# A change to a kernel

A Trainium2 kernel in raw Bass. Each change is traced through the code before it is run; then its result is given, and at the end why.

## The inputs

From the reference program:

~~~python
D_MODEL = 1024
BATCH = 1
SEQ = 1024
DEPTH = 1
GRID_W = 64
CTX_LEN = 256
MLA_HEADS = 8
QK_NOPE = 128
QK_ROPE = 64
V_DIM = 128
Q_LORA = 384
KV_LORA = 256
ROPE_BASE = 10000.0
ROPE_PAIRS = QK_ROPE // 4
Q_BLOCK = 128
ATTN_SCALE = (QK_NOPE + QK_ROPE) ** -0.5
MLA_WIDTH = MLA_HEADS * V_DIM
ML_HEADS = 4
ML_INNER = 1024
ML_HEAD_DIM = ML_INNER // ML_HEADS
QKV_BLOCK = 4
QKV_NBLK = ML_INNER // QKV_BLOCK
CONV_W = 5
CHUNK = 128
N_EXPERTS = 16
EXPERT_FF = 1024
CAP_FACTOR = 2
EPS = 1e-6
IN_SIZES = (Q_LORA, KV_LORA, QK_ROPE, ML_INNER, ML_INNER, D_MODEL, D_MODEL)
IN_DIM = Q_LORA + KV_LORA + QK_ROPE + 2 * ML_INNER + 2 * D_MODEL
DEPTH_2 = 2
D_MIX = D_MODEL
W_F = D_MIX // 4
W_ATT = D_MIX // 4
W_CONV = D_MIX // 4
W_POOL = D_MIX // 4
HEAD_DIM = 64
N_HEADS = W_ATT // HEAD_DIM
N_KV_HEADS = N_HEADS // 2
GQA = N_HEADS // N_KV_HEADS
KV_DIM = N_KV_HEADS * HEAD_DIM
ATT_SCALE = HEAD_DIM ** -0.5
ROPE_FREQS = HEAD_DIM // 4
ROPE_THETA = 10000.0
F_HEADS = 4
def setup_inputs(seed=0):
    out = dict(first_inputs(seed))
    for name, value in second_inputs(seed + 1).items():
        if name != "x":
            out[name + "_2"] = value
    return out
def setup_inputs(seed=0):
    import zlib
    import numpy as np
    out = dict(_drawn_inputs(seed))
    spreads = {}
    factors = {'ctx': 5.923,
     'c_ctx': 4.805,
     'b_mod': 3.984,
     'norm1': 8.0,
     'q_norm': 8.0,
     'w_uq': 4.228,
     'kv_norm': 8.0,
     'conv_b': 8.0,
     'ml_norm': 8.0,
     'ml_skip': 8.0,
     'norm2': 8.0,
     'final_norm': 2.93,
     'ctx_2': 8.0,
     'c_ctx_2': 6.458,
     'b_mod_2': 2.769,
     'q_gain_2': 23.506,
     'k_gain_2': 23.594,
     'conv_b_2': 42.648,
     'pool_scale_2': 10.571}
    for name, (base, spread) in spreads.items():
        noise = np.random.default_rng([zlib.crc32(name.encode()), seed]).standard_normal(out[name].shape)
        drawn = base * np.exp(spread * noise) if base else spread * noise
        out[name] = __import__('jax').numpy.asarray(drawn.astype(out[name].dtype))
    for name, factor in factors.items():
        out[name] = (out[name] * factor).astype(out[name].dtype)
    return out
~~~

## The kernel

This version passes the check below. Parts that the changes do not touch are left out, as marked.

~~~python
from contextlib import ExitStack
import numpy as np
import concourse.bass as bass
from concourse import mybir
F32 = mybir.dt.float32
FR = mybir.dt.float32r
I32 = mybir.dt.int32
U32 = mybir.dt.uint32
ALU = mybir.AluOpType
ACT = mybir.ActivationFunctionType
AX = mybir.AxisListType
ds = bass.ds
P = 128
# ... lines 14 to 16 left out
N_LAT, N_CTX = 1024, 256
N_ALL = N_CTX + N_LAT
LT, CT = N_LAT // P, N_CTX // P
NT = LT + CT
EPS = 1e-6
LAT_CHUNKS = [(256, 512), (768, 512)]
ALL_CHUNKS = LAT_CHUNKS + [(0, 256)]
# ... lines 24 to 37 left out
H2, KVH, HD = 4, 2, 64
# ... lines 39 to 55 left out
    inv = (10000.0 ** (-np.arange(16, dtype=f) / f(16))).astype(f)
# ... lines 57 to 86 left out
    def sb(self, name, shape, dt=F32, side=None):
        return self.enter_context(self.nc.sbuf_tensor(f"{self.tag}_{name}", shape, dt, side=side))
    def ps(self, name, shape, dt=F32):
        return self.enter_context(self.nc.psum_tensor(f"{self.tag}_{name}", shape, dt))
    def sem(self, name):
        self.sems.append(self.nc.alloc_semaphore(f"{self.tag}_{name}"))
        return self.sems[-1]
# ... lines 94 to 100 left out
        self.eng, self.sem, self.n, self.base = eng, sem, 0, 0
# ... lines 102 to 105 left out
def accumulate(nc, out, pairs):
    last = len(pairs) - 1
    for n, (lhsT, rhs) in enumerate(pairs):
        mm = nc.tensor.matmul(out, lhsT, rhs, start=n == 0, stop=n == last)
    return mm
# ... lines 111 to 122 left out
def spread(ap, parts=P):
    return bass.AP(tensor=ap.tensor, offset=ap.offset, ap=[[0, parts]] + [list(x) for x in ap.ap])
def modulation(nc, g):
    io = g.io
# ... lines 127 to 129 left out
        raw = ph.sb("raw", [P, 2, P])
# ... lines 131 to 139 left out
        total, var, root, inv = (ph.sb(n, [P, NT]) for n in ("total", "var", "root", "inv"))
# ... lines 141 to 161 left out
            def _(pool):
                pool.memset(raw[:], 0.0).then_inc(zero, 1)
                pool.memset(g.ones[:], 1.0)
                pool.memset(g.pick[:], 0.0).then_inc(zero, 1)
                pool.wait_ge(zero, 2)
                pool.memset(g.pick[:, 32:33], 1.0).then_inc(picked, 1)
# ... lines 168 to 327 left out
        for n, (src, t) in enumerate(self.pairs):
# ... lines 329 to 348 left out
        for n, (_, col) in enumerate(self.tiles):
# ... lines 350 to 357 left out
        for n, (s, _) in enumerate(self.tiles):
# ... lines 359 to 389 left out
        self.total = ph.sb("total", [P, NT, 2])
        self.var, self.root, self.inv = (ph.sb(n, [P, 2, 2]) for n in ("var", "root", "inv"))
# ... lines 392 to 531 left out
    for i, (name, _) in enumerate(FIRST):
# ... lines 533 to 547 left out
        for side in range(2):
# ... lines 549 to 557 left out
    src, at, _ = MOD_BLOCKS[n]
# ... lines 559 to 563 left out
def project_first(nc, g):
    io = g.io
    KH = KD // 2
    n_out = W_PAD - 2 * PAD
    with Phase(nc, "in") as ph:
        raw, raw_in = g.raw, g.raw_in
# ... lines 570 to 613 left out
        with nc.Block() as block:
# ... lines 615 to 684 left out
            def _(pe):
# ... lines 686 to 729 left out
                def gates(t):
                    pe.wait_ge(xc_done, t + 1)
                    for c, (c0, cn) in enumerate(ALL_CHUNKS):
                        a = padded(c0 // P)
                        out = gacc[32 * c:32 * c + 16, 0:cn]
                        nc.tensor.matmul(out, g.wg2[:, t, :], xc[:, c0:c0 + cn], start=t == 0, stop=False,
                                         skip_group_check=True)
                        mm = nc.tensor.matmul(out, g.wg2[:, KD + t, :], xm[:, a:a + cn], start=False, stop=t == KD - 1,
                                              skip_group_check=True)
# ... lines 739 to 978 left out
def attention(nc, g):
    io = g.io
    with Phase(nc, "att") as ph:
# ... lines 982 to 984 left out
        kh, klo = ph.sb("kh", [P, 2, N_ALL], FR), ph.sb("klo", [P, 2, N_ALL], FR)
# ... lines 986 to 990 left out
        pT = ph.sb("pT", [P, 2, NT, P])
# ... lines 992 to 995 left out
        sc = ph.ps("sc", [P, 2, 3, BANK])
        tb = ph.ps("tb", [P, 2, BANK])
        wt_in = ph.sem("wt_in")
        full = [ph.sem(f"full{b}") for b in range(2)]
        free = [ph.sem(f"free{b}") for b in range(2)]
        high, sum_ready, qp_high, qp_ready = ph.sem("high"), ph.sem("sum_ready"), ph.sem("qp_high"), ph.sem("qp_ready")
        cos_done = ph.sem("cos_done")
        scored, maxed, bias_ready, exped = ph.sem("scored"), ph.sem("maxed"), ph.sem("bias_ready"), ph.sem("exped")
        inv_ready, p_ready = ph.sem("inv_ready"), ph.sem("p_ready")
        p_turned = ph.sem("p_turned")
        cs_in, y_out, y_gated = ph.sem("cs_in"), ph.sem("y_out"), ph.sem("y_gated")
        x_skip, x_gated, y_mul = ph.sem("x_skip"), ph.sem("x_gated"), ph.sem("y_mul")
        sm_in = [ph.sem(f"sm_in{j}") for j in range(2)]
        ROPE_USE, NOPE_USE, ROT_USE, KEY_USE, VAL_USE, PROJ, TURN = 0, 2, 4, 6, 9, 12, 3
        USES = PROJ + TURN * LT
        LAG = 2
        GROUPS = [(0, 4), (4, 4), (8, 2)]
# ... lines 1013 to 1036 left out
        with nc.Block() as block:
            @block.sync
            def _(sp):
                def load(head, j, first):
# ... lines 1041 to 1077 left out
            def _(pe):
# ... lines 1079 to 1120 left out
                def turn(head, t, c, more=None):
                    def make(b):
                        t0, tn = GROUPS[c]
# ... lines 1124 to 1133 left out
                def output(t, j):
                    return lambda b: accumulate(nc, tb[:, b, 2 * P:3 * P], [
                        (v[:, j, k, :], pT[:, t % 2, k, :]) for k in range(NT)])
# ... lines 1137 to 1166 left out
            def _(act):
# ... lines 1168 to 1196 left out
                def copy_turned(head, t, c):
                    t0, tn = GROUPS[c]
                    b, earlier = turn_use(head, t, c)
                    act.wait_ge(full[b], earlier + 1)
                    act.activation(pT[:, t % 2, t0:t0 + tn, :].rearrange("p t d -> p (t d)"),
                                   tb[:, b, 0:tn * P], ACT.Copy).then_inc(free[b], 1)
# ... lines 1203 to 1218 left out
            def _(dve):
# ... lines 1220 to 1234 left out
                def low(head, n, order, lo, hi):
# ... lines 1236 to 1255 left out
                def copy_output(b, head, t):
                    return dve.tensor_copy(g.yT[:, ds(head, 1), t * P:(t + 1) * P].rearrange("p o n -> p (o n)"),
                                           tb[:, b, 2 * P:3 * P])
                def copy_last(head, t, first=False):
                    t0, tn = GROUPS[TURN - 1]
# ... lines 1261 to 1290 left out
HALF = 64
def head_inputs(sp, g, head):
    two = slice(2 * head, 2 * head + 2)
# ... lines 1294 to 1296 left out
def gate_rows(nc, g):
    io = g.io
    with Phase(nc, "gro") as ph:
# ... lines 1300 to 1302 left out
        ends, ms = ph.sb("ends", [P, 2]), ph.sb("ms", [P, 1])
# ... lines 1304 to 1319 left out
        with nc.Block() as block:
            @block.sync
            def _(sp):
                for s in range(2):
                    sp.dma_start(rowb[:, s, :], rows(g.modrow[s])[48:96]).then_inc(back_in, 16)
                head_inputs(sp, g, 0)
                for q, sem in ((0, row_ready), (1, wi_done)):
                    sp.wait_ge(sem, 1)
                    for d in range(2):
                        sp.dma_start(g.rows_dram[q, d].rearrange("c h t -> (c h) t"), rowx[lat_rows(d), q, :]).then_inc(rows_out, 16)
                sp.wait_ge(rows_out, 64)
            @block.gpsimd
            def _(pool):
                pool.memset(cat[:], 0.0).then_inc(cleared, 1)
                pool.memset(start[:], 0.0).then_inc(cleared, 1)
# ... lines 1335 to 1369 left out
            def _(dve):
                step = Steps(dve, dve_step)
                forth, turn = slice(0, HALF), slice(HALF, P)
# ... lines 1373 to 1424 left out
def mlstm(nc, g):
    io = g.io
    with Phase(nc, "mls") as ph:
# ... lines 1428 to 1447 left out
        full = [ph.sem(f"full{b}") for b in range(2)]
# ... lines 1449 to 1465 left out
        def projections():
# ... lines 1467 to 1472 left out
            def tokens(q, dst):
                for c in range(0, NT, 2):
                    parts = []
# ... lines 1476 to 1490 left out
        with nc.Block() as block:
# ... lines 1492 to 1547 left out
            def _(pe):
# ... lines 1549 to 1569 left out
                def output(head, m):
                    u, d, c = step_of(m)
                    gm = head * NO + m
                    pe.wait_ge(p_ready, gm + 1)
                    pe.wait_ge(ct_done, head * NU + 2 * (u - 1) + d + 1)
                    if gm >= 2:
                        pe.wait_ge(h_out, gm - 1)
                    tile = slice(c * P, (c + 1) * P)
                    accumulate(nc, H[:, d, 0:DH + 1], [(pm[:, gm % 4, :], v[:, CT + c, :])] + [
                        (qw[:, d, t, tile], ct[:, u % 2, d, t, :]) for t in range(2)]).then_inc(h_full, 1)
# ... lines 1580 to 1595 left out
            def _(act):
# ... lines 1597 to 1616 left out
                def leave(head, m):
# ... lines 1618 to 1704 left out
    io = g.io
# ... lines 1706 to 1711 left out
def readout(nc, g):
    with Phase(nc, "rdo") as ph:
# ... lines 1714 to 1719 left out
        by_pool = [t for t in range(KD) if t % 2 == 0]
        with nc.Block() as block:
            @block.sync
            def _(sp):
                for t in range(KD):
                    sp.dma_start(s1[:, t, :], g.s1_dram[t]).then_inc(s1_in[t], 16)
                merge_operands(sp, g)
            @block.gpsimd
            def _(pool):
                for t in by_pool:
                    pool.wait_ge(gated, t + 1)
                    pool.tensor_tensor(hn[:, t, :], hn[:, t, :], g.yT[:, t, :], ALU.add).then_inc(pooled, 1)
            @block.tensor
            def _(pe):
                for t in range(KD):
                    if t >= 4:
                        pe.wait_ge(gated, t - 3)
                    for c in range(LT):
                        if t == 0:
                            pe.wait_ge(odd if c % 2 else even, c // 2 + 1)
                        mm = pe.transpose(tp[:, t % 4, c // 4, (c % 4) * P:(c % 4 + 1) * P],
                                          g.hs[:, c, t * P:(t + 1) * P], g.ident[:])
                    mm.then_inc(turned, 1)
            @block.scalar
            def _(act):
                act.wait_ge(var_done, 1)
                act.activation(ss[:], ss[:], ACT.Sqrt).then_inc(root_done, 1)
                act.wait_ge(inv_done, 1)
                for c in range(1, LT, 2):
                    for h in range(ML_HEADS):
                        cols = slice(h * DH, (h + 1) * DH)
                        ins = act.activation(g.hs[:, c, cols], g.hs[:, c, cols], ACT.Copy, scale=ss[:, c, h:h + 1])
                    ins.then_inc(odd, 1)
# ... lines 1753 to 1770 left out
def merge(nc, g):
    io = g.io
    with Phase(nc, "mrg") as ph:
        mT, w, wr, g1, a2, b2, n2, loaded = g.hn, g.w_out, g.wr, g.g1, g.a2, g.b2, g.n2, g.merge_in
# ... lines 1775 to 1786 left out
        at = ph.ps("at", [P, BANK])
# ... lines 1788 to 1791 left out
        h2_done, turned, h2t_done, logits, nmax, exped, aff, aff_t, aff_c, dve_step = (ph.sem(n) for n in (
# ... lines 1793 to 1796 left out
            def _(sp):
                for n in range(LT):
                    if n >= 2:
                        sp.wait_ge(stored[n % 2], 32 * (n // 2))
                    sp.dma_start(x[:, n % 2, :], io["x"][n * P:(n + 1) * P, :]).then_inc(x_in[n % 2], 16)
            @block.gpsimd
            def _(pool):
                pool.memset(g.affT[:], 0.0).then_inc(aff_clear, 1)
                for n in range(LT):
                    pool.wait_ge(h2_done, n + 1)
                    pool.dma_start(g.x1[n * P:(n + 1) * P, :], x[:, n % 2, :]).then_inc(stored[n % 2], 16)
                    pool.dma_start(g.h2[n * P:(n + 1) * P, :], h2[:, n % 2, :]).then_inc(stored[n % 2], 16)
                for j in range(2):
                    pool.wait_ge(stored[j], 16 * LT)
# ... lines 1811 to 1934 left out
def expert_units():
    units = [("w_e_gate", 0), ("w_e_up", 0)]
# ... lines 1937 to 1943 left out
    src = g.io[name][e].rearrange("(u k p) n -> u p k n", p=P, k=2)
# ... lines 1945 to 1954 left out
        both = ph.sb("both", [P, 4, N_EXP])
# ... lines 1956 to 1961 left out
            def _(sp):
                sp.dma_start(g.g2[:], spread(g.modrow[0, 5 * D:6 * D])).then_inc(g.g2_in, 16)
                for m in range(RAW_RING):
                    expert_unit(sp, g, m)
# ... lines 1966 to 1986 left out
            def _(pe):
                pe.wait_ge(found, 1)
                for q, (src, row) in enumerate(((val, 0), (idf, 0), (val_r, 32), (idf_r, 32))):
                    mm = nc.tensor.matmul(tp[:, q * N_EXP:(q + 1) * N_EXP], src[:], g.ident[0:HALF_ROWS, row:row + N_EXP],
                                          start=True, stop=True)
                mm.then_inc(turned, 1)
def experts(nc, g):
    with Phase(nc, "exp") as ph:
        raw, raw_in = g.raw, g.raw_in
# ... lines 1996 to 2003 left out
        flat = lambda ps: ps[:].rearrange("p b n -> p (b n)")
# ... lines 2005 to 2014 left out
            def _(sp):
                for m in range(RAW_RING, UNITS):
                    sp.wait_ge(*low_of(m - RAW_RING))
                    expert_unit(sp, g, m)
# ... lines 2019 to 2203 left out
Q_AT, K_AT, V_AT, UF_AT, ZF_AT, ZA_AT, N_PARTS = 0, 2, 3, 4, 6, 8, 10
# ... lines 2205 to 2210 left out
def project_in(nc, g, l, last, streams, flat):
    io = g.io
# ... lines 2213 to 2217 left out
    lo = streams[0][1]
    with Phase(nc, f"pr{l}") as ph:
        raw, raw_in = g.raw, g.raw_in
# ... lines 2221 to 2250 left out
        own = [c for c in ALL_CHUNKS if c[0] >= lo]
# ... lines 2252 to 2261 left out
        with nc.Block() as block:
# ... lines 2263 to 2286 left out
            def _(pool):
                norm.gpsimd(pool)
                pool.memset(tc[:], 0.0).then_inc(zeroed, 1)
                for j in range(2):
                    pool.memset(up[:, j, :], 0.0).then_inc(zeroed, 1)
                pool.memset(pw[:], 0.0).then_inc(zeroed, 1)
            @block.tensor
            def _(pe):
# ... lines 2295 to 2335 left out
                def turn(tile):
                    at = K_AT if tile == T_K else Q_AT + tile - T_Q
                    if tile == T_K:
                        pe.wait_ge(k_normed, 1)
                    for n, (c0, cn) in enumerate(LAT_CHUNKS, turned[tile]):
                        into_ex(n, lambda out: accumulate(nc, out[:, 0:cn], [(g.rot[:], g.parts[:, at, c0:c0 + cn])]))
# ... lines 2342 to 2440 left out
            def _(dve):
# ... lines 2442 to 2544 left out
                def low_piece(m, j):
                    if 0 <= m < HALF_RING:
                        two = slice(j * KH // 2, (j + 1) * KH // 2)
                        dve.wait_ge(high, m + 1)
                        ins = dve.tensor_tensor(wl[:, m, two], raw[:, m, two], wh[:, m, two].bitcast(F32), ALU.subtract)
                        if j:
                            ins.then_inc(low, 1)
# ... lines 2552 to 2555 left out
                for i in range(len(ORDER)):
# ... lines 2557 to 2577 left out
                    if i == 13:
                        rope(T_K)
                        pooled_sums(0)
                    if i == 14:
                        pooled_sums(1)
                    if 16 <= i < 16 + len(pooled) // 2:
                        pool_out(2 * (i - 16))
# ... lines 2585 to 2697 stand in the diff
                scores(0)
                scores(1)
                for n, (h, q0, keys) in enumerate(items):
                    pe.wait_ge(exped, n + 1)
                    gs = groups(keys)
# ... lines 2703 to 2772 stand in the diff
                    dve.tensor_reduce(st[:, n % 2, 0:1], sc[:, n % 2].rearrange("p b n -> p (b n)")[:, 0:keys],
                                      AX.X, ALU.max).then_inc(maxed, 1)
# ... lines 2775 to 2813 stand in the diff
def fourier(nc, g, l, streams):
    with Phase(nc, f"f{l}") as ph:
        turned = ph.sb("turned", [P, 2, 2, BANK])
        turned_c = ph.sb("turned_c", [P, 2, 2, P])
        fold = ph.sb("fold", [P, 2, 2, BANK])
        fold_c = ph.sb("fold_c", [P, 2, 2, P])
        mid, mid_c = ph.sb("mid", [P, 2, 2]), ph.sb("mid_c", [P, 2, 2])
# ... lines 2821 to 2826 left out
        B = ph.ps("b", [P, 4, BANK])
        names = ("w_full", "w_free", "folded", "turn_full", "even_turned", "odd_turned", "spectrum", "cos_out", "sin_out",
                 "out_full", "odd_done", "dve_step", "mid_done", "first_done")
        (w_full, w_free, folded, turn_full, even_turned, odd_turned, spectrum, cos_out, sin_out, out_full, odd_done,
         dve_step, mid_done, first_done) = (ph.sem(n) for n in names)
        work = [(N_CTX, BANK, fold, turned, ab, odd, w2, mid, 0)]
# ... lines 2833 to 2838 stand in the diff
                    for s in range(2):
                        ins = pool.tensor_copy(fo[:, s, :, 0:1], g.parts[:, UF_AT:UF_AT + 2, c0:c0 + 1])
                    ins.then_inc(first_done, 1)
            @block.tensor
            def _(pe):
                pe.wait_ge(g.four_in, 16 * g.n_four)
                for n, (*_, w, _, i) in enumerate(work):
                    for s in range(2):
                        for k in range(2):
                            mm = accumulate(nc, B[:, 2 * i + s, k * 2 * P:(k + 1) * 2 * P],
                                            [(g.small[:, i, s, :], g.wf[:, k, :])])
                    mm.then_inc(w_full, 1)
                def turn(c0, half, fo, dst):
                    for s in range(2):
                        pe.wait_ge(folded, 2 * (0 if half == BANK else 1) + s + 1)
                        pe.wait_ge(first_done, 1 if half == BANK else 2)
                        for f in range(2):
                            for k in range(half // P):
                                bank = A[:, 2 * s + f, k * P:(k + 1) * P] if half == BANK else \
                                    A[:, 0, (2 * s + f) * P:(2 * s + f + 1) * P]
                                mm = pe.transpose(bank, fo[:, s, f, k * P:(k + 1) * P], g.ident[:])
# ... lines 2860 to 2863 left out
                def transform(half, tn, table, s, out):
                    for f in range(2):
                        for k in range(half // P):
                            mm = nc.tensor.matmul(out(s, f), tn[:, s, f, k * P:(k + 1) * P], table[:, s, k, 0:half],
                                                  start=k == 0, stop=k == half // P - 1)
                    return mm
                def middle(half, tn, out):
                    for f in range(2):
                        mm = accumulate(nc, out[:, f:f + 1], [(tn[:, 0, f, k * P:(k + 1) * P], g.alt[:, BANK:BANK + 1])
                                                              for k in range(half // P)])
                    return mm
                def leave(half, a, m, w, out, mid_at):
                    for j in range(2):
                        accumulate(nc, mid_at[:, 2 + j:3 + j], [(w[:, 0, f, j * P:(j + 1) * P], m[:, f, 0:1])
                                                               for f in range(2)])
                    for j in range(2):
                        for s in range(2):
                            mm = accumulate(nc, out(j, s), [(w[:, s, f, j * P:(j + 1) * P], a[:, f, s, :]) for f in range(2)])
                        mm.then_inc(out_full, 1)
# ... lines 2883 to 2904 left out
            def _(act):
                for n, (*_, w, _, i) in enumerate(work):
                    act.wait_ge(w_full, n + 1)
                    act.activation(w[:].rearrange("p s k n -> p s (k n)"), B[:, 2 * i:2 * i + 2, :], ACT.Copy).then_inc(w_free, 1)
                for f in range(2):
                    act.wait_ge(turn_full, 3 + f)
                    act.activation(turned[:, 1, f, :], A[:, 2 + f, :], ACT.Copy).then_inc(odd_turned, 1)
                act.wait_ge(spectrum, 2)
                for f in range(2):
                    act.activation(ab[:, f, 1, :], B[:, 2 * f + 1, :], ACT.Copy).then_inc(sin_out, 1)
                for j in range(2):
                    act.wait_ge(out_full, j + 1)
                    act.activation(odd[:, j, :], B[:, 2 * j + 1, :], ACT.Copy).then_inc(odd_done, 1)
            @block.vector
            def _(dve):
                step = Steps(dve, dve_step)
                u = g.parts[:, UF_AT:UF_AT + 2, :]
                for c0, half, fo, *_ in work:
                    for s in range(2):
                        dve.tensor_tensor(fo[:, s, :, 1:half], u[:, :, c0 + 1:c0 + half],
                                          back(u[:, :, c0 + 2 * half - 1:c0 + 2 * half], half - 1),
                                          ALU.subtract if s else ALU.add).then_inc(folded, 1)
# ... lines 2927 to 2948 left out
                def leave(j, c0, half, even, od, mid_at, n):
# ... lines 2950 to 2965 left out
def project_out(nc, g, l, jobs, normed=None):
    io = g.io
    with Phase(nc, f"po{l}") as ph:
# ... lines 2969 to 2976 left out
        total, var, root, inv = (ph.sb(n, [P, NT]) for n in ("total", "var", "root", "inv"))
        acc = ph.ps("acc", [P, 2, 2, BANK])
        loaded = ph.sem("loaded")
# ... lines 2980 to 2983 left out
        multiplied, y_done, out_done = ph.sem("multiplied"), ph.sem("y_done"), ph.sem("out_done")
# ... lines 2985 to 2988 left out
        with nc.Block() as block:
            @block.sync
            def _(sp):
                for s in range(2):
                    a = (48 + l * 24 + 16) * P
                    sp.dma_start(gate[:, s, :], spread(g.modrow[s, a:a + D])).then_inc(loaded, 16)
                for n, (src, _, _, _) in enumerate(tiles):
                    if n >= 2:
                        sp.wait_ge(out_done, n - 1)
                    sp.dma_start(x[:, n % 2, :], src).then_inc(x_in[n % 2], 16)
# ... lines 2999 to 3012 left out
            def _(pe):
                for n in range(len(tiles)):
                    if n >= 2:
                        pe.wait_ge(y_done, n - 1)
                    pe.wait_ge(o_low, 2 * n + 2)
                    three_terms(nc, pe, acc[:, n % 2], oh[:, n % 2], ol[:, n % 2], wh, wl, w_low if n == 0 else None
                                ).then_inc(multiplied, 1)
            @block.scalar
            def _(act):
                def tile_high(n):
                    if n < len(tiles):
# ... lines 3024 to 3026 left out
                        for h in range(2):
                            act.activation(oh[:, n % 2, 4 * h:4 * h + 4], g.o_halves[h][:, :, col:col + P], ACT.Copy).then_inc(o_high, 1)
                tile_high(0)
                act.wait_ge(g.wo_in, 16)
                for k in range(KD):
                    act.activation(wh[:, k], w[:, k], ACT.Copy).then_inc(w_high, 1)
                    if k == 0:
                        tile_high(1)
                def rows_normed(n):
                    act.wait_ge(out_done, n + 1)
                    act.activation(junk[:, n % 2], y[:, n % 2, :], ACT.Square, accum_out=total[:, n:n + 1]).then_inc(squared, 1)
# ... lines 3038 to 3042 left out
                    act.activation(xn[:, n % 2, :], y[:, n % 2, :], ACT.Copy, scale=inv[:, n:n + 1]).then_inc(xn_done, 1)
# ... lines 3044 to 3050 left out
            def _(dve):
                def tile_low(n):
                    if n < len(tiles):
                        col = tiles[n][3]
                        for h in range(2):
                            at = slice(4 * h, 4 * h + 4)
                            dve.wait_ge(o_high, 2 * n + h + 1)
                            dve.tensor_tensor(ol[:, n % 2, at], g.o_halves[h][:, :, col:col + P], oh[:, n % 2, at].bitcast(F32),
                                              ALU.subtract).then_inc(o_low, 1)
                def scales(n):
                    dve.wait_ge(squared, n + 1)
                    dve.tensor_scalar(var[:, n:n + 1], total[:, n:n + 1], 1.0 / D, EPS, ALU.mult, ALU.add).then_inc(var_done, 1)
                    dve.wait_ge(root_done, n + 1)
                    dve.reciprocal(inv[:, n:n + 1], root[:, n:n + 1]).then_inc(inv_done, 1)
                tile_low(0)
                for k in range(KD):
                    dve.wait_ge(w_high, k + 1)
                    dve.tensor_tensor(wl[:, k], w[:, k], wh[:, k].bitcast(F32), ALU.subtract).then_inc(w_low, 1)
                    if k == 0:
                        tile_low(1)
                dve.wait_ge(loaded, 32)
                for n, (_, _, s, _) in enumerate(tiles):
# ... lines 3073 to 3076 left out
                    if normed is not None and n >= 2:
                        dve.wait_ge(xn_done, n - 1)
                    dve.tensor_tensor(y[:, j, :], acc[:, j].rearrange("p c n -> p (c n)"), gate[:, s, :],
                                      ALU.mult).then_inc(y_done, 1)
                    tile_low(n + 2)
                    dve.wait_ge(x_in[j], 16 * (n // 2 + 1))
                    dve.wait_ge(y_done, n + 1)
                    dve.tensor_tensor(y[:, j, :], y[:, j, :], x[:, j, :], ALU.add).then_inc(out_done, 1)
                    if normed is not None and n:
                        scales(n - 1)
                if normed is not None:
                    scales(len(tiles) - 1)
def second_operands(sp, g, l, streams):
    io = g.io
    for i, (name, _, n) in enumerate(reversed(streams)):
        sp.dma_start((g.dft, g.dft_c)[i][:], io["t_fold_" + name].rearrange("s (k p) n -> p s k n", p=P)).then_inc(g.four_in, 16)
        sp.dma_start(g.small[:, i], io["t_dftd_" + name].rearrange("s p n -> p s n")).then_inc(g.four_in, 16)
# ... lines 3094 to 3100 stand in the diff
    streams = [("lat", N_CTX, N_LAT)] if last else [("ctx", 0, N_CTX), ("lat", N_CTX, N_LAT)]
    with ExitStack() as outer:
        parts = ExitStack()
        g.parts = sb("parts", [P, N_PARTS, N_ALL], parts, tag=f"l{l}", side="right")
        flat = g.parts[:].rearrange("p t n -> p (t n)")
        g.rq = sb("rq", [P, NT, H2], outer, tag=f"l{l}")
        o_high = sb("o_high", [P, 4, N_ALL], outer, tag=f"l{l}")
        g.o = {4 + k: o_high[:, k, :] for k in range(4)}
        with ExitStack() as projecting:
            g.hT, g.hT_low = (sb(n, [P, KD, N_ALL], projecting, dt=FR, tag=f"l{l}") for n in ("h_high", "h_low"))
            with Phase(nc, f"pw{l}") as pw:
                if not last:
                    pw.sems.append(g.scattered)
                g.raw = pw.sb("raw", [P, HALF_RING, KD // 2, P])
                g.raw_in = [pw.sem(f"raw_in{m}") for m in range(HALF_RING)]
                project_in(nc, g, l, last, streams, flat)
        o_low = sb("o_low", [P, 4, N_ALL], outer, tag=f"l{l}")
        g.o.update({k: o_low[:, k, :] for k in range(4)})
        g.o_halves = (o_low, o_high)
        with Phase(nc, f"wo{l}") as wo:
            g.wo, g.wo_in = wo.sb("w", [P, KD, D]), wo.sem("wo_in")
# ... lines 3122 to 3128 left out
            parts.close()
            if last:
                project_out(nc, g, l, [(x, g.out.rearrange("b n d -> (b n) d"), 0, N_CTX, LT)])
            else:
                project_out(nc, g, l, [(xc, None, 1, 0, CT), (x, g.xb, 0, N_CTX, LT)], g.xn)
class Shared:
    pass
def program(nc, io, out):
    g = Shared()
    g.io, g.out = io, out
    with ExitStack() as whole:
        def sb(name, shape, stack=whole, dt=F32, tag="g", side=None):
            return stack.enter_context(nc.sbuf_tensor(f"{tag}_{name}", shape, dt, side=side))
        def dram(name, shape, dt=F32):
            return nc.dram_tensor("g_" + name, shape, dt).ap()
        g.ident, g.rev, g.ones, g.block64, g.rot = (sb(n, [P, P]) for n in ("ident", "rev", "ones", "block64", "rot"))
# ... lines 3145 to 3168 left out
        with ExitStack() as moe:
            with ExitStack() as first:
                g.gts = sb("gts", [P, NT, 16], first)
                with ExitStack() as att:
# ... lines 3173 to 3176 left out
                    with scr, Phase(nc, "iw") as iw:
                        g.hT, g.hT_low = (iw.sb(n, [P, KD, N_ALL], FR) for n in ("h_high", "h_low"))
                        g.raw = iw.sb("raw", [P, HALF_RING, KD // 2, P])
                        g.raw_in = [iw.sem(f"raw_in{m}") for m in range(HALF_RING)]
# ... lines 3181 to 3187 left out
                g.cols = sb("cols", [P, ML_HEADS, NT, 4, 2], first)
# ... lines 3189 to 3207 left out
                g.raw = wts.sb("raw", [P, RAW_RING, 2, D])
# ... lines 3209 to 3226 left out
    arrays, io = {}, {}
    def give(name, a):
        arrays[f"in_{name}"] = a
        io[name] = nc.dram_tensor(f"in_{name}", a.shape, mybir.dt.from_np(a.dtype), kind="ExternalInput").ap()
# ... lines 3231 to 3239 left out
~~~

## The check

Each version is built for the chip and then run in the instruction-level simulator with its race detector on. The run must end, and the outputs must be finite and agree with the reference within bounds. A version can fail by a data race, a semaphore race, a deadlock, NaN or inf, wrong values, a read of memory that it has not written, or a refusal by the build. The simulator fills memory that was never written with NaN and refuses most reads of bytes that still belong to an earlier tile.

## Change 1, to the kernel above

~~~diff
--- before.py
+++ after.py
@@ -2585,113 +2585,122 @@
                         pool_out(2 * (i - 16) + 1)
 def attention_2(nc, g, l, last, prefetch):
     with Phase(nc, f"at{l}") as ph:
+        flat = g.wo[:].rearrange("p k n -> p (k n)")
+        pT = flat[:, 0:4 * NT * P].rearrange("p (j t n) -> p j t n", j=4, t=NT)
         raw = ph.sb("raw", [P, N_ALL])
-        kh, klo = ph.sb("kh", [P, N_ALL], FR), ph.sb("klo", [P, N_ALL], FR)
-        q = ph.sb("q", [P, 2, N_ALL], FR)
+        kh, klo = ph.sb("kh", [P, KVH, N_ALL], FR), ph.sb("klo", [P, KVH, N_ALL], FR)
+        q = ph.sb("q", [P, H2, N_ALL], FR)
         v = ph.sb("v", [P, NT, P])
-        p = ph.sb("p", [P, 2, N_ALL])
-        pT = ph.sb("pT", [P, 2, NT, P])
+        p = flat[:, 4 * NT * P:6 * NT * P].rearrange("p (j n) -> p j n", j=2)
         st = ph.sb("st", [P, 2, 2])
-        total, inv = ph.sb("total", [P, 4]), ph.sb("inv", [P, 4])
-        y = [g.parts[:, V_AT, :].rearrange("p (t n) -> p t n", n=P), ph.sb("y", [P, NT, P])]
+        total, inv = ph.sb("total", [P, 4]), ph.sb("inv", [P, 8])
         sc = ph.ps("sc", [P, 2, 3, BANK])
         tb = ph.ps("tb", [P, 2, BANK])
         full = [ph.sem(f"full{b}") for b in range(2)]
         free = [ph.sem(f"free{b}") for b in range(2)]
-        names = ("scored", "maxed", "bias_ready", "exped", "inv_ready", "raw_in", "high", "low", "y_done",
-                 "cleared", "y_turned", "pool_high", "pool_low", "first_in", "p_turned")
-        scored, maxed, bias_ready, exped, inv_ready, raw_in, high, low, y_done, cleared, y_turned, pool_high, pool_low, first_in, p_turned = (
-            ph.sem(n) for n in names)
-        items = []
-        for h in range(H2):
-            items += [(h, N_CTX + t * P, N_ALL) for t in range(LT)]
+        names = ("scored", "maxed", "bias_ready", "exped", "inv_ready", "raw_in", "high", "low", "cleared", "pool_high",
+                 "pool_low", "q0_in", "q1_in", "p_turned", "y_gated", "y_scaled")
+        (scored, maxed, bias_ready, exped, inv_ready, raw_in, high, low, cleared, pool_high, pool_low, q0_in, q1_in,
+         p_turned, y_gated, y_scaled) = (ph.sem(n) for n in names)
+        units = []
+        for j in range(KVH):
+            units += [(j, N_CTX + t * P, N_ALL) for t in range(LT)]
             if not last:
-                items += [(h, t * P, N_CTX) for t in range(CT)]
-        per_head = len(items) // H2
+                units += [(j, t * P, N_CTX) for t in range(CT)]
+        items = [(2 * j + side, q0, keys) for j, q0, keys in units for side in range(2)]
+        per_group = len(items) // KVH
         groups = lambda keys: [(a, min(4, keys // P - a)) for a in range(0, keys // P, 4)]
         V_USES = 3
         first_use = [V_USES + sum(len(groups(k)) for _, _, k in items[:n]) for n in range(len(items) + 1)]
         lo = N_CTX if last else 0
-        ends = [(t, c, min(4, NT - c)) for t in range(2) for c in range(lo // P, NT, 4)]
-        loads = [("k", 0), ("q", 0), ("q", 1), ("q", 2), ("k", 1), ("q", 3)]
-        KEYS_0, QUERIES_0, KEYS_1 = 0, 1, 4
-        own = [KEYS_0, QUERIES_0, KEYS_1]
-        by_pool = [i for i in range(len(loads)) if i not in own]
-        need = ((low, 2), (pool_low, 1), (pool_low, 2), (pool_low, 3))
-        splits_at = {2 * per_head - 2: KEYS_1}
-        def loaded(eng, i):
-            if i == QUERIES_0:
-                eng.wait_ge(first_in, 32)
-            else:
-                eng.wait_ge(raw_in, 32 * (i if i > QUERIES_0 else i + 1))
-        def split_done(eng, i):
-            if i in own:
-                eng.wait_ge(low, own.index(i) + 1)
-            else:
-                eng.wait_ge(pool_low, by_pool.index(i) + 1)
-        def source(i):
-            return p[:, 1, :] if i == QUERIES_0 else raw
-        def half(h):
-            return slice((h % 2) * HD, (h % 2) * HD + HD)
+        def side_of(n):
+            return slice((n % 2) * HD, (n % 2) * HD + HD)
+        def leaves(n):
+            return n // 2 - 1 if n % 2 == 0 and n else None
+        def last_use(n):
+            return first_use[n + 1] - 1
         with nc.Block() as block:
             @block.sync
             def _(sp):
-                for i, (what, h) in enumerate(loads):
-                    if i > QUERIES_0:
-                        split_done(sp, i - 1 if i > QUERIES_0 + 1 else KEYS_0)
-                    if i == 3:
-                        split_done(sp, QUERIES_0)
-                        prefetch(sp)
+                def load(what, h, dst, sem):
                     for side in range(2):
                         src = g.parts[h * HD:(h + 1) * HD, K_AT, :] if what == "k" else \
-                            g.parts[half(h), Q_AT + h // 2, lo:]
-                        sp.dma_start(source(i)[side * HD:(side + 1) * HD, 0 if what == "k" else lo:], src).then_inc(
-                            first_in if i == QUERIES_0 else raw_in, 16)
+                            g.parts[side_of(h), Q_AT + h // 2, lo:]
+                        sp.dma_start(dst[side * HD:(side + 1) * HD, 0 if what == "k" else lo:], src).then_inc(sem, 16)
+                load("k", 0, raw, raw_in)
+                load("q", 0, pT[:, 2].rearrange("p t n -> p (t n)"), q0_in)
+                load("q", 1, pT[:, 3].rearrange("p t n -> p (t n)"), q1_in)
+                sp.wait_ge(low, 2)
+                load("k", 1, raw, raw_in)
+                prefetch(sp)
+                for n, h in enumerate((2, 3)):
+                    sp.wait_ge(pool_low, n + 2)
+                    load("q", h, raw, raw_in)
             @block.gpsimd
             def _(pool):
-                pool.memset(klo[HD:, :].bitcast(F32), 0.0).then_inc(cleared, 1)
-                pool.wait_ge(cleared, 1)
-                for n, i in enumerate(by_pool):
-                    h = loads[i][1]
-                    loaded(pool, i)
-                    if n:
-                        pool.wait_ge(pool_low, n)
-                    if h >= 2:
-                        pool.wait_ge(scored, (h - 1) * per_head)
-                    pool.tensor_copy(q[:, h % 2, lo:], raw[:, lo:]).then_inc(pool_high, 1)
-                    pool.wait_ge(pool_high, n + 1)
-                    pool.tensor_tensor(q[HD:, h % 2, lo:], raw[HD:, lo:], q[HD:, h % 2, lo:].bitcast(F32),
-                                       ALU.subtract).then_inc(pool_low, 1)
+                for j in range(KVH):
+                    pool.memset(klo[HD:, j, :].bitcast(F32), 0.0).then_inc(cleared, 1)
+                pool.wait_ge(cleared, 2)
+                pool.wait_ge(q1_in, 32)
+                src = pT[:, 3].rearrange("p t n -> p (t n)")
+                pool.tensor_copy(q[:, 1, lo:], src[:, lo:]).then_inc(pool_high, 1)
+                pool.wait_ge(pool_high, 1)
+                pool.tensor_tensor(q[HD:, 1, lo:], src[HD:, lo:], q[HD:, 1, lo:].bitcast(F32), ALU.subtract).then_inc(pool_low, 1)
+                pool.wait_ge(pool_low, 1)
+                pool.wait_ge(raw_in, 64)
+                pool.tensor_copy(kh[:, 1, :], raw[:]).then_inc(pool_high, 1)
+                pool.wait_ge(pool_high, 2)
+                pool.tensor_tensor(klo[0:HD, 1, :], raw[0:HD, :], kh[0:HD, 1, :].bitcast(F32), ALU.subtract).then_inc(pool_low, 1)
+                for n, h in enumerate((2, 3)):
+                    pool.wait_ge(pool_low, n + 2)
+                    pool.wait_ge(raw_in, 96 + 32 * n)
+                    pool.tensor_copy(q[:, h, lo:], raw[:, lo:]).then_inc(pool_high, 1)
+                    pool.wait_ge(pool_high, n + 3)
+                    pool.tensor_tensor(q[HD:, h, lo:], raw[HD:, lo:], q[HD:, h, lo:].bitcast(F32), ALU.subtract).then_inc(pool_low, 1)
             @block.tensor
             def _(pe):
-                def turn(n, srcs, more=None):
+                def turn(n, srcs, sem=None):
                     b = n % 2
                     if n >= 2:
                         pe.wait_ge(free[b], n // 2)
                     for k, src in enumerate(srcs):
                         mm = pe.transpose(tb[:, b, k * P:(k + 1) * P], src, g.ident[:])
-                    if more is not None:
-                        mm.then_inc(p_turned, 1)
-                        mm = output(b, more)
+                    mm.then_inc(full[b] if sem is None else sem, 1)
+                def output(b, u):
+                    j, _, keys = units[u]
+                    nk = keys // P
+                    pe.wait_ge(inv_ready, 2 * u + 2)
+                    for k in range(nk):
+                        for side in range(2):
+                            rows_out = slice(side * HD, (side + 1) * HD)
+                            nc.tensor.matmul(tb[rows_out, b, 2 * P:3 * P], v[:, k, j * HD:(j + 1) * HD], pT[:, (2 * u + side) % 4, k, :],
+                                             start=k == 0, stop=k == nk - 1, skip_group_check=True)
+                    for side in range(2):
+                        rows_out = slice(side * HD, (side + 1) * HD)
+                        n = (2 * u + side) % 8
+                        mm = nc.tensor.matmul(tb[rows_out, b, 3 * P:4 * P], inv[:, n:n + 1].to_broadcast([P, HD]), g.ident[:],
+                                              start=True, stop=True, skip_group_check=True)
                     mm.then_inc(full[b], 1)
-                def output(b, n):
-                    h, _, keys = items[n]
-                    return accumulate(nc, tb[:, b, 2 * P:2 * P + HD], [
-                        (pT[:, n % 2, k, :], v[:, k, (h // 2) * HD:(h // 2 + 1) * HD]) for k in range(keys // P)])
+                def taken_out(m):
+                    pe.wait_ge(free[m % 2], m // 2 + 1)
+                    pe.wait_ge(free[1 - m % 2], (m - 1) // 2 + 1)
                 def scores(n):
                     h, q0, keys = items[n]
                     if n == 0:
-                        pe.wait_ge(cleared, 1)
-                    if n % per_head == 0:
-                        pe.wait_ge(*need[h])
-                        if h == 2:
-                            split_done(pe, KEYS_1)
+                        pe.wait_ge(cleared, 2)
+                        pe.wait_ge(low, 2)
+                    if n == 1:
+                        pe.wait_ge(pool_low, 1)
+                    if n == per_group:
+                        pe.wait_ge(pool_low, 3)
+                    if n == per_group + 1:
+                        pe.wait_ge(pool_low, 4)
                     if n >= 2:
                         pe.wait_ge(exped, n - 1)
                     for c0 in range(0, keys, BANK):
                         cols = slice(c0, min(c0 + BANK, keys))
                         mm = accumulate(nc, sc[:, n % 2, c0 // BANK, 0:cols.stop - c0], [
-                            (q[:, h % 2, q0:q0 + P], kh[:, cols]), (q[:, h % 2, q0:q0 + P], klo[:, cols])])
+                            (q[:, h, q0:q0 + P], kh[:, h // 2, cols]), (q[:, h, q0:q0 + P], klo[:, h // 2, cols])])
                     mm.then_inc(scored, 1)
                 for c, (t0, tn) in enumerate(groups(N_ALL)):
                     turn(c, [g.parts[:, V_AT, (t0 + k) * P:(t0 + k + 1) * P] for k in range(tn)])
@@ -2703,70 +2712,47 @@
                     for c, (t0, tn) in enumerate(gs):
                         if c == min(1, len(gs) - 1) and n + 2 < len(items):
                             scores(n + 2)
-                        more = n - 1 if c == len(gs) - 1 and n else None
-                        if more is not None:
-                            m = first_use[n] - 1
-                            pe.wait_ge(free[m % 2], m // 2 + 1)
-                            if first_use[n] - first_use[n - 1] > 1:
-                                pe.wait_ge(free[1 - m % 2], (m - 1) // 2 + 1)
-                        turn(first_use[n] + c, [p[:, n % 2, (t0 + k) * P:(t0 + k + 1) * P] for k in range(tn)], more)
+                        m = first_use[n] + c
+                        out = c == len(gs) - 1 and leaves(n) is not None
+                        turn(m, [p[:, n % 2, (t0 + k) * P:(t0 + k + 1) * P] for k in range(tn)], p_turned if out else None)
+                        if out:
+                            taken_out(first_use[n] - 1)
+                            output(m % 2, leaves(n))
                 end = first_use[-1]
-                for m in (end - 1, end - 2):
-                    pe.wait_ge(free[m % 2], m // 2 + 1)
-                output(end % 2, len(items) - 1).then_inc(full[end % 2], 1)
-                pe.wait_ge(y_done, 1)
-                for n, (t, c0, cn) in enumerate(ends):
-                    for c in range(cn):
-                        mm = pe.transpose(sc[:, n // 3, n % 3, c * P:(c + 1) * P],
-                                          y[t][:, c0 + c, :], g.ident[:])
-                    mm.then_inc(y_turned, 1)
+                taken_out(end - 1)
+                output(end % 2, len(units) - 1)
             @block.scalar
             def _(act):
                 def exp(n):
                     h, q0, keys = items[n]
                     act.wait_ge(bias_ready, n + 1)
-                    if n == 2:
-                        m = first_use[1] - 1
-                        act.wait_ge(full[m % 2], m // 2 + 1)
-                    if n > 2:
-                        act.wait_ge(p_turned, n - 2)
+                    if n >= 2:
+                        if leaves(n - 2) is None:
+                            m = last_use(n - 2)
+                            act.wait_ge(full[m % 2], m // 2 + 1)
+                        else:
+                            act.wait_ge(p_turned, leaves(n - 2) + 1)
                     act.activation(p[:, n % 2, 0:keys], sc[:, n % 2].rearrange("p b n -> p (b n)")[:, 0:keys], ACT.Exp,
                                    bias=st[:, n % 2, 1:2], scale=g.rq[:, q0 // P, h:h + 1],
                                    accum_out=total[:, n % 4:n % 4 + 1]).then_inc(exped, 1)
-                def split_high(i):
-                    what, h = loads[i]
-                    loaded(act, i)
-                    if i == KEYS_1:
-                        act.wait_ge(scored, 2 * per_head)
-                    if what == "k":
-                        act.activation(kh[:], raw[:], ACT.Copy).then_inc(high, 1)
-                    else:
-                        act.activation(q[:, h % 2, lo:], source(i)[:, lo:], ACT.Copy).then_inc(high, 1)
                 def copy_turned(m, dst, w):
                     act.wait_ge(full[m % 2], m // 2 + 1)
                     act.activation(dst, tb[:, m % 2, 0:w], ACT.Copy).then_inc(free[m % 2], 1)
-                split_high(KEYS_0)
-                split_high(QUERIES_0)
+                act.wait_ge(raw_in, 32)
+                act.activation(kh[:, 0, :], raw[:], ACT.Copy).then_inc(high, 1)
+                act.wait_ge(q0_in, 32)
+                src = pT[:, 2].rearrange("p t n -> p (t n)")
+                act.activation(q[:, 0, lo:], src[:, lo:], ACT.Copy).then_inc(high, 1)
                 for c, (t0, tn) in enumerate(groups(N_ALL)):
                     copy_turned(c, v[:, t0:t0 + tn, :].rearrange("p t d -> p (t d)"), tn * P)
                 exp(0)
                 for n in range(len(items)):
-                    if n in splits_at:
-                        split_high(splits_at[n])
                     if n + 1 < len(items):
                         exp(n + 1)
                     for c, (t0, tn) in enumerate(groups(items[n][2])[:-1]):
-                        copy_turned(first_use[n] + c, pT[:, n % 2, t0:t0 + tn, :].rearrange("p t d -> p (t d)"), tn * P)
+                        copy_turned(first_use[n] + c, pT[:, n % 4, t0:t0 + tn, :].rearrange("p t d -> p (t d)"), tn * P)
             @block.vector
             def _(dve):
-                def split_low(i):
-                    what, h = loads[i]
-                    dve.wait_ge(high, own.index(i) + 1)
-                    if what == "k":
-                        dve.tensor_tensor(klo[0:HD, :], raw[0:HD, :], kh[0:HD, :].bitcast(F32), ALU.subtract).then_inc(low, 1)
-                    else:
-                        dve.tensor_tensor(q[HD:, h % 2, lo:], source(i)[HD:, lo:], q[HD:, h % 2, lo:].bitcast(F32),
-                                          ALU.subtract).then_inc(low, 1)
                 def maximum(n):
                     h, q0, keys = items[n]
                     dve.wait_ge(scored, n + 1)
@@ -2775,39 +2761,37 @@
                     dve.wait_ge(maxed, n + 1)
                     dve.tensor_scalar(st[:, n % 2, 1:2], st[:, n % 2, 0:1], g.rq[:, q0 // P, h:h + 1], -1.0,
                                       ALU.mult, ALU.mult).then_inc(bias_ready, 1)
-                def copy_output(b, n):
-                    h, q0, _ = items[n]
-                    dve.wait_ge(inv_ready, n + 1)
-                    return dve.tensor_scalar(y[h // 2][:, q0 // P, half(h)], tb[:, b, 2 * P:2 * P + HD], inv[:, n % 4:n % 4 + 1],
-                                             None, ALU.mult)
+                def leave(b, u):
+                    j, q0, _ = units[u]
+                    y = g.o[2 + j][:, q0:q0 + P]
+                    dve.tensor_tensor(y, tb[:, b, 2 * P:3 * P], g.parts[:, ZA_AT + j, q0:q0 + P], ALU.mult).then_inc(y_gated, 1)
+                    dve.wait_ge(y_gated, u + 1)
+                    return dve.tensor_tensor(y, y, tb[:, b, 3 * P:4 * P], ALU.mult)
                 def copy_last(n):
                     t0, tn = groups(items[n][2])[-1]
-                    m = first_use[n + 1] - 1
+                    m = last_use(n)
                     dve.wait_ge(full[m % 2], m // 2 + 1)
-                    ins = dve.tensor_copy(pT[:, n % 2, t0:t0 + tn, :].rearrange("p t d -> p (t d)"), tb[:, m % 2, 0:tn * P])
-                    if n:
-                        ins = copy_output(m % 2, n - 1)
+                    ins = dve.tensor_copy(pT[:, n % 4, t0:t0 + tn, :].rearrange("p t d -> p (t d)"), tb[:, m % 2, 0:tn * P])
+                    if leaves(n) is not None:
+                        ins = leave(m % 2, leaves(n))
                     ins.then_inc(free[m % 2], 1)
-                split_low(KEYS_0)
-                split_low(QUERIES_0)
+                dve.wait_ge(high, 1)
+                dve.tensor_tensor(klo[0:HD, 0, :], raw[0:HD, :], kh[0:HD, 0, :].bitcast(F32), ALU.subtract).then_inc(low, 1)
+                dve.wait_ge(high, 2)
+                src = pT[:, 2].rearrange("p t n -> p (t n)")
+                dve.tensor_tensor(q[HD:, 0, lo:], src[HD:, lo:], q[HD:, 0, lo:].bitcast(F32), ALU.subtract).then_inc(low, 1)
                 maximum(0)
-                for n, (h, q0, keys) in enumerate(items):
-                    if n in splits_at:
-                        split_low(splits_at[n])
+                for n in range(len(items)):
                     if n + 1 < len(items):
                         maximum(n + 1)
                     dve.wait_ge(exped, n + 1)
-                    dve.reciprocal(inv[:, n % 4:n % 4 + 1], total[:, n % 4:n % 4 + 1]).then_inc(inv_ready, 1)
+                    dve.reciprocal(inv[:, n % 8:n % 8 + 1], total[:, n % 4:n % 4 + 1]).then_inc(inv_ready, 1)
                     if n:
                         copy_last(n - 1)
                 copy_last(len(items) - 1)
                 end = first_use[-1]
                 dve.wait_ge(full[end % 2], end // 2 + 1)
-                copy_output(end % 2, len(items) - 1).then_inc(y_done, 1)
-                for n, (t, c0, cn) in enumerate(ends):
-                    dve.wait_ge(y_turned, n + 1)
-                    cols = slice(c0 * P, (c0 + cn) * P)
-                    dve.tensor_tensor(g.o[2 + t][:, cols], sc[:, n // 3, n % 3, 0:cn * P], g.parts[:, ZA_AT + t, cols], ALU.mult)
+                leave(end % 2, len(units) - 1).then_inc(y_scaled, 1)
 def back(ap, n):
     (step, parts), *rest = [list(x) for x in ap.ap]
     return bass.AP(tensor=ap.tensor, offset=ap.offset, ap=[[step, parts]] + rest[:-1] + [[-rest[-1][0], n]])
@@ -2833,6 +2817,9 @@
         if len(streams) == 2:
             work.append((0, P, fold_c, turned_c, ab_c, odd_c, w2_c, mid_c, 1))
         with nc.Block() as block:
+            @block.sync
+            def _(sp):
+                sp.dma_start(g.wo[:], g.io["w_out_2"][l].rearrange("(k p) n -> p k n", p=P)).then_inc(g.wo_in, 16)
             @block.gpsimd
             def _(pool):
                 for c0, half, fo, *_ in work:
@@ -3094,7 +3081,6 @@
     sp.dma_start(g.wf[:], io["w_fourier_2"][l].rearrange("(k p) n -> p k n", p=P)).then_inc(g.four_in, 16)
     sp.dma_start(g.alt[:], io["t_alt"]).then_inc(g.four_in, 16)
     g.n_four = 2 * len(streams) + 2
-    sp.dma_start(g.wo[:], io["w_out_2"][l].rearrange("(k p) n -> p k n", p=P)).then_inc(g.wo_in, 16)
 def layer(nc, g, l, sb):
     last = l == 1
     x, xc = (g.xb, None) if last else (g.xa, g.io["ctx_2"])
~~~

### Trace

1. Hunks in order.
- Allocation: `pT` (4 slots) and `p` (2 slots) become views of `g.wo`; `kh`, `klo` gain a KVH axis, `q` holds 4 heads, `inv` has 8 columns, `y` goes; new semaphores `q0_in`, `q1_in`, `y_gated`, `y_scaled`.
- Work list: `units` are (kv head, tile); `items` alternate the two heads of a unit; `leaves`, `last_use` are new.
- SP, Pool: loads into `raw`, `pT[:, 2]`, `pT[:, 3]`; Pool splits q1, k1, q2, q3.
- PE: `output` writes `tb[rows_out, b, 2P:3P]` and `3P:4P`; `taken_out` is new; final transposes go.
- ACT: `exp` waits change; splits of k0, q0 inline; `pT` slot `n % 4`.
- DVE: `leave` writes `g.o[2 + j]`; the reciprocal goes to `inv[:, n % 8]`.
- `fourier`, `second_operands`: the `g.wo` load moves into `fourier`.

2. Views of `g.wo`. `[P, KD, D]` is 8192 floats per partition. `pT` takes 0:5120, `p` 5120:7680, in bounds and disjoint. The load into `g.wo` now sits in the `fourier` block. The calls of both phases and the code of `Phase` are left out, so their order cannot be traced; `prefetch` no longer touches `g.wo`.

3. SBUF space. Added per partition: `kh` +5120, `klo` +5120, `q` +10240, `inv` +16 bytes. Removed: `p` 10240, `pT` 10240, `y` 5120. The total shrinks by about 5 KiB.

4. Counts, layer 0 (`lo` = 0). 20 units, 40 items, `per_group` = 20. Lat items have groups (0,4), (4,4), (8,2); ctx items have (0,2). `first_use[n]` = 3+3n up to n=16 (51), then 52, 53, 54, `first_use[20]` = 55, `end` = 107. Layer 1: 32 items, `end` = 99.

5. Reuse of `raw`. k0 raises `raw_in` to 32; ACT waits 32, copies (`high` 1), DVE waits `high` 1 and reads `raw` (`low` 1). `sp.wait_ge(low, 2)` holds the k1 load until both reads end, so 32 can only come from k0. Pool waits `raw_in` 64, splits k1 (`pool_low` 2). SP waits `pool_low` 2 before q2 (96) and 3 before q3 (128). Pool waits 96 and 128. One pair of DMAs is in flight per wait value.

6. Staging in `pT[:, 2]`, `pT[:, 3]`: can a turned copy overwrite staged queries? Slot 2 is first written by `copy_turned` of item 2, after `full`, after `exped` 3, after scores, and `scores(0)` waited `low` 2, the last read of slot 2. Slot 3 is first written for item 3; `scores(1)` waited `pool_low` 1. Both chains are closed by semaphores.

7. Operands of scores. n=0 needs q0, kh0, klo0: `cleared` 2, `low` 2. n=1 needs q1: `pool_low` 1. n=20 (h=2): `pool_low` 3 covers k1 and q2. n=21: `pool_low` 4. `klo[HD:]` is zeroed for both j, `klo[0:HD]` written by the splits. In layer 1, q columns start at 256 and every `q0` ≥ 256. No slot of `q`, `kh` is rewritten, so the removed `scored` waits are not needed.

8. Increments of `full`/`free`. An `out` use gives `p_turned` on the transposes and `full[b]` in `output`; every other use gives `full[b]` in `turn`. Each use m before `end` has one `full` and one `free`, so `m // 2 + 1` still counts. `free` for use m+2 needs `full` of m+2, which waited `free` of m, so ACT and DVE increments are ordered.

9. Bank layout of an `out` use. The last group has tn=2: transposes at columns 0:256, output 256:384, scale 384:512, one bank. DVE reads only after `full[b]`, carried by the last matmul; the Trainium skill, "TensorE: Matmul & The Clock Gate", states that matmuls start and end in program order. `copy_last` frees the bank on the final `leave` instruction.

10. Two interleaved groups in one bank. Side 0 writes partitions 0:64, side 1 64:128. The Trainium skill, "PSUM — Partial Sum Buffer", says a first matmul clears bits only over the quadrants it writes, and that different column tiles may share a bank while row tiles may not. Both have K=128 from partition 0, so they are column tiles on disjoint quadrants. The scale matmuls start after k = nk−1 and clear bits, not data.

11. Values. `lhsT = v[:, k, j*HD:]` [keys, 64], `rhs = pT` [keys, queries] gives [d, query]; head 2j+side lands on rows side·64 of `g.o[2 + j]`, as the old `y[h // 2]` with `half(h)` transposed. The scale: `lhsT[k, m] = inv[k]`, times identity, gives `inv[query]` on every row. The step-0 read stays inside the partition; whether the build accepts `to_broadcast` on a stationary fp32 operand the Trainium skill does not say. Each DVE instruction of `leave` has one PSUM input.

12. Reads of `pT` by `output`. n=2: m=11, `taken_out(8)` waits `free[0]` ≥ 5 (use 8) and `free[1]` ≥ 4 (use 7). Item 1 uses 6, 7, 8; use 6 precedes 8 on its bank; item 0's uses 3 to 5 likewise. n=18 (ctx): m=53, `taken_out(52)` waits `free[0]` ≥ 27 (use 52, item 17), `free[1]` ≥ 26 (use 51, item 16). End: `taken_out(106)` waits uses 106 and 105; use 105 was the last user of bank 107 % 2 = 1.

13. Overwrite of `pT` slots. `output(u)` runs in item 2u+2 and reads slots of items 2u, 2u+1. They are rewritten by items 2u+4, 2u+5, whose copies wait a `full` raised by later PE instructions. Item 2u+2's own copies use slot (2u+2) % 4, a different one.

14. Overwrite of `p`. `exp(2)`: `leaves(0)` is None, waits use 5, `full[1]` ≥ 3. `exp(3)`: use 8. `exp(4)`: `p_turned` ≥ 1, raised in item 2. `exp(2i+2)` waits `p_turned` ≥ i, item 2i's count.

15. `inv` and `total`. PE waits `inv_ready` ≥ 2u+2. Column n % 8 is rewritten at n = 2u+8, after `copy_last(2u+2)` waited the `full` behind the scale matmuls. `total[:, n % 4]`: `exp(n+4)` waits `bias_ready` n+5 from `maximum(n+4)`, issued in trip n+3, after reciprocal n; further, `exp(n+4)` waits on item n+2's turn, which waited on `free` from `copy_last` of an item issued after reciprocal n.

16. Deadlock. At n=2 PE needs `free` of use 8 from `copy_last(1)`, in DVE trip 2, before it issues the turn of use 10. Before it DVE needs `scored` 4 (issued in item 1) and `exped` 3. `exp(2)` precedes in ACT trip 1 and needs only use 5. Use 7's copy follows `exp(2)`. `exp(3)` needs `bias_ready` 4 and use 8's `full`, both earlier. For ctx items `scores(n+2)` precedes the turn and needs `exped` n+1, already waited. The cycle does not close.

17. `leave`. `y_gated` counts one per unit in order; the wait `u + 1` orders the in-place multiply after the first. Tiles of `g.o[2 + j]` cover 256:1280, plus 0:256 in layer 0.

18. Forecast. No traced wait fails, and no unwritten read or layout error appears. The riskiest new accesses are `output` reading `pT`, closed by `taken_out(first_use[n] - 1)`, and the staging slots, closed by `pe.wait_ge(low, 2)` and `pe.wait_ge(pool_low, 1)`. Residual risks: a build refusal of the broadcast operand, and the phase order around `g.wo`. The version should pass.

Verdict before the run: it passes the check (chance of passing: 72 in 100).

### Result

The version passed the check. It also gave the right result on a Trainium2 chip.

## Why change 1 passed

A near version failed with a data race:

~~~text
RaceCondition: Serialization hazard (Pool instruction with Q7 core 0 writing SBUF partitions 64-79 then Pool instruction with Q7 core 4 writing SBUF partitions 64-79): the earlier instruction is Pool instruction #397 and engine Pool is only synchronized with Pool instructions through #395 when the current instruction issues; two Q7 cores both reading, or both writing, the same 16 SBUF partitions at the same time can corrupt data and hang the Pool engine (seen on trn2 hardware). Make the Pool engine wait for the earlier instruction's completion before it issues the current one.
Earlier instruction:
[cut]
~~~

From that version to this one:

~~~diff
--- before.py
+++ after.py
@@ -2641,4 +2641,5 @@
                 for j in range(KVH):
                     pool.memset(klo[HD:, j, :].bitcast(F32), 0.0).then_inc(cleared, 1)
+                pool.wait_ge(cleared, 2)
                 pool.wait_ge(q1_in, 32)
                 src = pT[:, 3].rearrange("p t n -> p (t n)")
@@ -2646,5 +2647,5 @@
                 pool.wait_ge(pool_high, 1)
                 pool.tensor_tensor(q[HD:, 1, lo:], src[HD:, lo:], q[HD:, 1, lo:].bitcast(F32), ALU.subtract).then_inc(pool_low, 1)
-                pool.wait_ge(cleared, 2)
+                pool.wait_ge(pool_low, 1)
                 pool.wait_ge(raw_in, 64)
                 pool.tensor_copy(kh[:, 1, :], raw[:]).then_inc(pool_high, 1)
@@ -2652,4 +2653,5 @@
                 pool.tensor_tensor(klo[0:HD, 1, :], raw[0:HD, :], kh[0:HD, 1, :].bitcast(F32), ALU.subtract).then_inc(pool_low, 1)
                 for n, h in enumerate((2, 3)):
+                    pool.wait_ge(pool_low, n + 2)
                     pool.wait_ge(raw_in, 96 + 32 * n)
                     pool.tensor_copy(q[:, h, lo:], raw[:, lo:]).then_inc(pool_high, 1)
~~~

The weakest place is the Pool stream, which mixes operands that start at partition 64 with operands that start at 0. The rule comes from the message: two Q7 cores must not both read, or both write, the same 16 partitions at once. Cores are counted from the operand's start partition. The Trainium skill, "GPSIMD Engine Reference", gives the ground: consecutive Pool instructions are no barrier between the cores.

`pool.memset(klo[HD:, j, :]...)` starts at 64, so core 0 writes partitions 64-79. `pool.tensor_copy(q[:, 1, lo:], ...)` starts at 0, so core 4 writes them. The tensors differ, but the partitions are the same. In the near version only `pool.wait_ge(q1_in, 32)`, a DMA wait, stood between them. Instruction #397 is likely the second memset: Pool was synchronized through #395, which fits both memsets being unwaited. This version puts `pool.wait_ge(cleared, 2)` directly behind the memsets, where the old kernel had `pool.wait_ge(cleared, 1)`.

The same pairing recurs between the subtraction into `q[HD:, 1, lo:]` and the copy into `kh[:, 1, :]`. The `raw_in` 64 wait follows from `low`, not from Pool, so `pool.wait_ge(pool_low, 1)` is what closes it; the old kernel had `pool.wait_ge(pool_low, n)`. No run that lacks only that wait is shown.

The trace in hindsight. The trace missed the risk that the near version shows. No step set Pool instructions against their Pool neighbours: step 7 cites `cleared` 2 only as the PE wait, and step 18 names other accesses as riskiest. Steps 5 to 8 and 12 to 14 carried the forecast, and their counts recompute.

Step 16 is false in "`exp(2)` ... needs only use 5": it also waits `bias_ready` ≥ 3.

Step 2 rested on left-out lines for `KD`, `D` and the phase order. The result settles both open doubts: the build takes the `to_broadcast` stationary operand, and the moved `g.wo` load gave right values, on the chip as well.

To carry over. When a change adds or reorders Pool compute instructions, write down each operand's start partition. Where two neighbours start at different partitions and both read, or both write, the same 16 partitions, even in different tensors, check that a wait on the earlier one's completion stands between them.
